# A change to a kernel

A Trainium2 kernel in raw Bass. Each change is traced through the code before it is run; then its result is given, and at the end why.

## The inputs

From the reference program:

~~~python
D_MODEL = 1024
BATCH = 1
SEQ = 256
DEPTH = 2
PLE_DIM = 256
NSA_HEADS = 8
NSA_HEAD_DIM = 64
NSA_GROUPS = 2
NSA_Q_PER_GROUP = NSA_HEADS // NSA_GROUPS
CMP_BLOCK = 32
CMP_STRIDE = 16
CMP_HIDDEN = 4 * NSA_HEAD_DIM
SLC_BLOCK = 64
N_SELECT = 16
WINDOW = 512
Q_BLOCK = 128
RET_HEADS = 4
RET_HEAD_DIM = 128
RET_CHUNK = 128
ROPE_BASE = 10000.0
D_FF = 4 * D_MODEL
EPS = 1e-6
MASK_VALUE = -1e30
FORCE_SCORE = 1e4
NSA_Q_W = NSA_HEADS * NSA_HEAD_DIM
NSA_KV_W = NSA_GROUPS * NSA_HEAD_DIM
NSA_GATE_W = 3 * NSA_HEADS
RET_W = RET_HEADS * RET_HEAD_DIM
IN_SPLITS = (NSA_Q_W, NSA_KV_W, NSA_KV_W, NSA_KV_W, NSA_KV_W, NSA_KV_W, NSA_KV_W, NSA_GATE_W,
             RET_W, RET_W, RET_W, RET_W, D_MODEL, D_MODEL)
D_IN = sum(IN_SPLITS)
N_META = 16
BLOCK = 128
PAD = BLOCK - N_META
ROPE_THETA = 10000.0
NORM_EPS = 1e-6
MASK_VALUE_2 = -1e30
MLA_HEADS = 8
MLA_Q_LORA = 256
MLA_KV_LORA = 128
MLA_NOPE = 64
MLA_ROPE = 32
MLA_V = 64
MLA_QK = MLA_NOPE + MLA_ROPE
SB_HEADS = 8
def setup_inputs(seed=0):
    out = dict(first_inputs(seed))
    for name, value in second_inputs(seed + 1).items():
        if name != "x":
            out[name + "_2"] = value
    return out
def setup_inputs(seed=0):
    import zlib
    import numpy as np
    out = dict(_drawn_inputs(seed))
    spreads = {}
    factors = {'nsa_q_norm': 4.635,
     'nsa_k_norm': 4.069,
     'cmp_pos_k': 8.0,
     'cmp_pos_v': 3.13,
     'norm_ple': 3.335,
     'ln1_g_2': 6.541,
     'mla_cq_norm_g_2': 8.0,
     'mla_ckv_norm_g_2': 8.0,
     'mla_q_norm_g_2': 8.0,
     'mla_k_norm_g_2': 8.0,
     'diff_q_norm_g_2': 8.0,
     'diff_k_norm_g_2': 8.0,
     'diff_lambda_2': 8.0,
     'diff_out_norm_g_2': 8.0,
     'gate_b_2': 8.0,
     'ln2_g_2': 3.762}
    for name, (base, spread) in spreads.items():
        noise = np.random.default_rng([zlib.crc32(name.encode()), seed]).standard_normal(out[name].shape)
        drawn = base * np.exp(spread * noise) if base else spread * noise
        out[name] = __import__('jax').numpy.asarray(drawn.astype(out[name].dtype))
    for name, factor in factors.items():
        out[name] = (out[name] * factor).astype(out[name].dtype)
    return out
~~~

## The kernel

This version passes the check below. Parts that the changes do not touch are left out, as marked.

~~~python
from contextlib import ExitStack
import numpy as np
import concourse.bass as bass
from concourse import mybir
ALU = mybir.AluOpType
ACT = mybir.ActivationFunctionType
F32 = mybir.dt.float32
F32R = mybir.dt.float32r
BF16 = mybir.dt.bfloat16
AX = mybir.AxisListType.X
D, DEPTH, SEQ, META = 1024, 2, 256, 16
KC = D // 128
# ... lines 13 to 16 left out
LAYERS = 2 * DEPTH
ALL = slice(0, 128)
UNIT = 2048
NRAW = NSPL = 3
AHEAD = NSPL - 1
# ... lines 22 to 25 left out
SB_, TB_, YB_ = 3, 5, 7
def unit_columns(u):
    layer = max(n for n in range(LAYERS) if u >= FIRST_UNIT[n])
    place = (layer >= DEPTH, u - FIRST_UNIT[layer])
    return {(False, 5): KC * 24, (True, 7): 1024}.get(place, UNIT)
def const_tables():
# ... lines 32 to 41 left out
    def rotation(size, half, first):
        r = np.zeros((128, 128))
        for base in range(first, size, 2 * half):
            for a in range(half):
# ... lines 46 to 59 stand in the diff
        return (pos[:, None] * inv[None, :].astype(f32)).astype(f32)
    a = angles(64)
    c["cos_diff"] = np.tile(np.cos(a).T, (4, 1))
    c["sin_diff"] = np.tile(np.sin(a).T, (4, 1))
# ... lines 64 to 80 left out
    c["stack"] = np.tile(np.eye(32), (4, 1))
    c["eps"] = np.full((128, 1), EPS)
    c["eps64"], c["eps96"] = np.full((128, 1), 64 * EPS), np.full((128, 1), 96 * EPS)
    order = [*BOTH, *FIRST, *(k for k in c if k not in BOTH + FIRST)]
    return {k: np.ascontiguousarray(c[k], dtype=np.float32) for k in order}
def offsets(sizes):
    at, out = 0, {}
    for name, n in sizes:
        out[name] = (at, n)
# ... lines 90 to 96 stand in the diff
    first, n1 = offsets(sizes(FIRST))
    second, n2 = offsets(sizes([k for k in tables if k not in BOTH + FIRST]))
    at = dict(both)
    at.update({k: (own + a, n) for k, (a, n) in {**first, **second}.items()})
    return at, own, n1, n2
# ... lines 102 to 113 left out
    def __call__(self, event, by=1):
        assert event not in self.at, event
# ... lines 116 to 118 left out
class Engine:
    def __init__(self, queue, step=None):
        self.queue, self.step, self.steps, self.passed = queue, step, 0, {}
    def wait_ge(self, signal, event):
        while event not in signal.at:
            yield
        self.wait_count(signal.sem, signal.at[event])
# ... lines 126 to 129 left out
    def stepped(self):
        self.steps += 1
        return self.step, 1
    def own(self):
        self.wait_count(self.step, self.steps)
class Signals:
    def __init__(self, semaphore):
        self.all = []
        def new(name):
            self.all.append(Signal(semaphore(name)))
# ... lines 140 to 145 stand in the diff
        self.landed = [new(f"landed_{n}") for n in range(NRAW)]
        self.product, self.norm_summed = new("product"), new("norm_summed")
        self.summed, self.turned, self.scored, self.applied = map(new, ("summed", "turned", "scored", "applied"))
        self.rotated, self.gate_turned, self.hidden_turned = map(new, ("rotated", "gate_turned", "hidden_turned"))
        self.pooled, self.suffixed = new("pooled"), new("suffixed")
        self.hi_made, self.evac_s, self.squared, self.h_hi, self.rs_made = map(
# ... lines 152 to 155 left out
        self.lo_made, self.evac_v, self.sums_v, self.h_lo, self.x_done = map(
            new, ("lo_made", "evac_v", "sums_v", "h_lo", "x_done"))
        self.normed, self.maxed, self.factored, self.scaled_v, self.copied_v, self.act_lo_v = map(
            new, ("normed", "maxed", "factored", "scaled_v", "copied_v", "act_lo_v"))
        self.f_lo, self.turned_v, self.cmp_v, self.small_v = map(new, ("f_lo", "turned_v", "cmp_v", "small_v"))
# ... lines 161 to 163 left out
        self.step = {e: semaphore(f"{e}_step") for e in ("tensor", "scalar", "vector", "gpsimd", "sync")}
# ... lines 165 to 170 left out
        self.ps = enter(nc.psum_tensor("ps", [128, 8, 512], F32))
        place = self.place
        self.raw = place("raw_units", NRAW, UNIT)
        self.hi = place("units_hi", NSPL, UNIT, dt=F32R)
        self.lo = place("units_lo", NSPL, UNIT, dt=F32R)
        self.consts = place("consts", self.own0 + max(self.n1, self.n2))
        self.x = place("x_res", KC, TOK2)
        self.h = [place(f"h_{n}", KC, TOK2, dt=F32R) for n in ("hi", "lo")]
        self.sq = place("sq", 2, 512)
        self.tmp = place("tmp", 2, TOK2)
        self.sums = place("sums", TOK2)
# ... lines 182 to 185 left out
        self.params = [place(f"params_{i}", n1 if i < DEPTH else n2) for i in range(LAYERS)]
        self.p_raw = place("p_raw", 2, SEQ)
        stage = self.at
# ... lines 189 to 191 left out
        after = self.at
# ... lines 193 to 201 left out
        self.rn1, self.rot1, self.hid = place("rn1", 512), place("rot1", 2, SEQ), place("hid", 2, 2, 32)
        self.kcmp, self.vcmp = place("kcmp", 16), place("vcmp", 128, parts=16)
        self.rq, self.rk = place("rq", 4, SEQ), place("rk", 4, SEQ)
# ... lines 205 to 220 left out
        after = self.at
# ... lines 222 to 257 left out
    def const(self, name, parts=ALL):
        a, n = self.const_at[name]
        return self.consts[parts, a:a + n]
    def param(self, layer, name, parts=ALL):
# ... lines 262 to 264 left out
        pair = {"h": self.h, "h2": self.h2, "yn": (self.yn_hi, self.yn_lo), "yr": self.h,
                "mix": self.mix1 if layer < DEPTH else self.mix2, "f": self.f1 if layer < DEPTH else self.f,
                "p": self.p, "c": (self.c_hi, self.c_lo), "o": (self.o_hi, self.o_lo),
                "stick": (self.stick_hi, self.stick_lo)}[name]
        return pair
    def gain(self, stage):
        what, layer = stage
        if what == "in":
            return self.start_gains[:, :KC] if layer == 0 else self.param(layer - 1, "g_next")
        return self.param(layer, {"mlp": "g_mlp" if layer < DEPTH else "g_ln2", "ple": "g_ple"}[what])
# ... lines 275 to 287 left out
    def __init__(self, key, unit, act, evac, c=0, kcs=KC, k0=0, form="weights", width=128, tail=0, start=True, stop=True,
                 stage=None, arg=None, by="v", keys=False):
        self.key, self.unit, self.act, self.evac, self.c, self.kcs, self.k0 = key, unit, act, evac, c, kcs, k0
        self.form, self.width, self.tail, self.start, self.stop = form, width, tail, start, stop
        self.stage, self.arg, self.by = stage, arg, by
        self.nt = layer_tokens(act[1]) if keys else query_tokens(act[1])
        self.bank = self.before = None
class Plan:
# ... lines 296 to 299 left out
    def put(self, *slot):
        self.slots.append(slot)
    def flush(self):
        while self.later:
            self.take(self.later.pop(0))
# ... lines 305 to 309 left out
    def chunk(self, stage, k):
        self.put("chunk", stage, k)
        self.later.append(("chunk_lo", stage, k))
# ... lines 313 to 323 left out
        p.before = self.in_bank.get(p.bank)
# ... lines 325 to 327 left out
        before, self.later = self.later, []
# ... lines 329 to 336 left out
        for half in halves:
# ... lines 338 to 349 left out
        for unit in (first, second):
            self.unit_end[unit[-1].unit] = unit[-1].key
        for half in range(2):
# ... lines 353 to 367 left out
    def project(self, key, unit, act, evac, args, kcs=KC, columns=UNIT, width=128, fresh=False, early=False, deferred=None, **how):
# ... lines 369 to 385 left out
        stage, act = ("mlp", layer), ("mix", layer, None)
# ... lines 387 to 391 left out
        stage, act = ("mlp", layer), ("h", layer, ("mlp", layer))
# ... lines 393 to 399 left out
        for pair in range(4):
# ... lines 401 to 415 left out
    def first_layer(self, layer):
        u0 = FIRST_UNIT[layer]
        stage = ("in", layer)
# ... lines 419 to 421 left out
        def normed(key, unit, name, first, **how):
            self.project((key, layer), unit, act, "normed", [(name, first + c, 1.0) for c in range(2)], stage=stage, **how)
        for n in range(4):
            self.w1_to_come.append(("w1_load", layer, n // 2, n % 2))
# ... lines 426 to 431 stand in the diff
        normed("k", u0 + 3, "zk", 0)
        self.put("z_sum", layer, 1)
# ... lines 434 to 491 left out
        for _ in range(2 if len(self.w1_to_come) == 2 else 1):
# ... lines 493 to 514 left out
        for which in range(2):
# ... lines 516 to 530 left out
        stage = ("in", layer)
# ... lines 532 to 535 left out
        def normed(key, unit, name, first, factor=1.0, **how):
# ... lines 537 to 608 left out
        for part in ("cq", "ckv"):
# ... lines 610 to 613 left out
    def attentions(self, layer):
# ... lines 615 to 665 left out
                self.put("diff_norm", layer, waiting.pop(0))
        while waiting:
            self.put("diff_norm", layer, waiting.pop(0))
# ... lines 669 to 682 stand in the diff
            self.second_layer(layer)
        assert self.next_unit == N_UNITS and not self.later
        return self.slots
def release(s, p):
    if p.evac == "residual":
        return [(s.x_done, (p.stage, p.arg))]
# ... lines 689 to 698 left out
def rope_operands(m, layer, which, n):
# ... lines 700 to 703 left out
    v, gain, turned = ((m.dq, "g_dq", m.rot_dq), (m.dk, "g_dk", m.rot_dk))[n // 2]
# ... lines 705 to 709 left out
def wide(z, rows, first=0):
    return z[:, first:].unsqueeze(1).to_broadcast([rows.stop - rows.start, 2, TOK2 - first])
def tensor_program(nc, m, s, plan):
    pe, ps = Engine(nc.tensor, s.step["tensor"]), m.ps
    matmul, transpose = nc.tensor.matmul, nc.tensor.transpose
    free = {b: [] for b in (SB_, SB_ + 1, TB_, TB_ + 1, YB_)}
    def wait_free(*banks):
# ... lines 717 to 727 stand in the diff
            yield from pe.wait_ge(s.h_lo if low else s.h_hi, (of, k))
            if of == ("in", DEPTH):
                yield from pe.wait_ge(s.act_lo_p if low else s.act_hi, "meta")
        elif name == "f":
            yield from pe.wait_ge(s.f_lo if low else s.f_hi, (layer, k))
        elif name == "mix":
            yield from pe.wait_ge(s.act_lo_v if low else s.act_hi, ("mix", layer, k))
        elif name == "o":
            yield from pe.wait_ge(s.act_lo_v if low else s.act_hi, ("o", layer, of, k))
            if of == 0 and first_query(layer) == 0:
                yield from pe.wait_ge(s.act_lo_v if low else s.act_hi, ("o", layer, of, "meta"))
        elif name == "yn":
            for t in range(2):
                yield from pe.wait_ge(s.act_lo_p if low else s.act_hi, ("yn", layer, t))
        else:
            event = (name, layer, k) if name == "c" else (name, layer)
            yield from pe.wait_ge((s.act_lo_v if name == "c" else s.act_lo_p) if low else s.act_hi, event)
    def three_passes(p, u, out, sides, start, stop, event, chunks=None):
        n = p.kcs
        split = (range(n - p.tail), range(n - p.tail, n)) if chunks is None else (chunks,)
# ... lines 748 to 754 stand in the diff
        if event is not None:
            i.then_inc(*s.product(event))
    def weights(u, kcs, low):
        return (m.hi, m.lo)[low][:, u % NSPL, :unit_columns(u)].rearrange("p (k c) -> p k c", k=kcs)
    def operands(p):
        layer, nt = p.act[1], p.nt
        pair = m.act("stick" if p.act[0] == "o" and p.act[2] == 1 else p.act[0], layer)
        width = pair[0].shape[2]
        u, cols = p.unit, slice(p.c * p.width, (p.c + 1) * p.width)
# ... lines 764 to 788 left out
        for chunks in (range(KC - 2), (KC - 2,), (last,)):
# ... lines 790 to 794 left out
    def ff2(p, kb, u):
        f, nt = m.act(*p.act[:2]), p.nt
        cols = slice(p.c * 128, (p.c + 1) * 128)
# ... lines 798 to 804 left out
        for half in range(2):
# ... lines 806 to 823 left out
        for n, (a, _) in enumerate((TILES1 if stage[1] < DEPTH else TILES2) if stage[0] == "in" else ()):
            i = matmul(ps[:, TB_, nt + n:nt + n + 1], m.sums[:, a:a + 128], m.const("ones")[:, 0:1], start=True, stop=True)
        i.then_inc(*s.norm_summed(stage))
        free[TB_] = [(s.rs_made, stage)]
    def nsa_norm(layer, name):
        event = ("nsa", layer, name)
# ... lines 830 to 832 left out
        free[TB_] = [(s.rms_made, event)]
# ... lines 834 to 839 left out
        free[YB_] = [(s.exped, ("gate", layer))]
# ... lines 841 to 868 left out
        free[TB_] = [(s.rms_made, ("kc", layer))]
    def nsa_scores(layer, n, kind, t, br, pair):
        yield from wait_free(SB_, SB_ + 1)
        for event in after_nsa(layer):
# ... lines 873 to 894 left out
    def nsa_turn(layer, n, kind, t, br, pair):
# ... lines 896 to 906 left out
        for b in range(2):
# ... lines 908 to 910 left out
            i.then_inc(*s.turned(("nsa", layer, n, b)))
        free[TB_] = [(s.turned_v, ("nsa", layer, n))]
        free[TB_ + 1] = [(s.copied_s, ("nsa", layer, n))]
    def nsa_apply(layer, n, kind, t, br, pair):
# ... lines 915 to 928 left out
                               m.vtok[:, kc, 128 * br + 64 * g:128 * br + 64 * g + 64], p, start=False, stop=True,
                               skip_group_check=True)
# ... lines 931 to 945 stand in the diff
            for pair in range(2):
                yield from pe.wait_ge(s.normed, ("rope", layer, which, pair))
        matmul(ps[:, SB_, 0:256], m.rk[:, h, 0:128], m.rq[:, h, :], start=True, stop=True)
        i = matmul(ps[:, SB_, 256:384], m.rk[:, h, 128:256], m.rq[:, h, 128:256], start=True, stop=True)
        i.then_inc(*s.scored(("ret", layer, h)))
        free[SB_] = [(s.small_v, ("decayed", layer, h))]
    def ret_turn(layer, n, h):
        a, e = slice(128 * h, 128 * h + 128), m.e1[:, h % 2, :]
        yield from pe.wait_ge(s.small_v, ("decayed", layer, h))
        for half in range(2):
# ... lines 956 to 960 left out
        i.then_inc(*s.applied(("ret", layer, h)))
        free[YB_] = [(s.squared, ("ret", layer, h))]
    def ret_apply(layer, n, h):
        yield from pe.wait_ge(s.squared, ("ret", layer, h))
        yield from wait_free(TB_)
        matmul(ps[:, TB_, :256], m.const("ones"), m.sq[:, h % 2, :256], start=True, stop=True).then_inc(*s.summed(("ret", layer, h)))
        free[TB_] = [(s.rms_made, ("ret", layer, h))]
# ... lines 968 to 980 left out
        free[TB_] = [(s.rms_made, ("latent", layer, part))]
    def key_rope(layer):
        up = slice(64, 96)
# ... lines 984 to 988 left out
        free[YB_] = [(s.small_v, ("kr_sin", layer))]
    def rope_norm(layer, which, n):
        v, rows, ones, _, turned = rope_operands(m, layer, which, n)
        event, nt = ("rope", layer, which, n), TOK2 - rope_first(layer, which, n)
        yield from wait_free(SB_, SB_ + 1)
        yield from pe.wait_ge(s.squared, event)
        for half in range(2):
# ... lines 996 to 1000 left out
        for half in range(2):
            i = matmul(ps[rows, TB_ + half, :nt], turned[rows, :rows.stop], v[:, half, :], start=True, stop=True)
        i.then_inc(*s.rotated(event))
        free[SB_] = free[SB_ + 1] = [(s.rms_made, event)]
        free[TB_] = free[TB_ + 1] = [(s.small_v, ("rope_sin", layer, which, n))]
# ... lines 1006 to 1009 left out
        for half in range(2):
            i = matmul(ps[rows, SB_ + half, :TOK2], m.const("ones", rows)[:, :96], m.ksq[:, half, :], start=True, stop=True)
        i.then_inc(*s.summed(("key", layer, n)))
        free[SB_] = free[SB_ + 1] = [(s.rms_made, ("key", layer, n))]
# ... lines 1014 to 1020 left out
        query, key, _ = softmax_operands(name)
        event = (name, layer, k)
# ... lines 1023 to 1047 left out
        e, _, _, width = softmax_memory(m, name)
        event, rows = (name, layer, k), TILES2[t][1]
# ... lines 1050 to 1067 left out
        _, pt, ptm, width = softmax_memory(m, name)
        _, _, value = softmax_operands(name)
        event, (q0, cols) = (name, layer, k), TILES2[t]
# ... lines 1071 to 1103 left out
        for half, q, k in heads:
            matmul(ps[:, SB_ + half, :SEQ], k[:, META:META + 128], q[:, META:], start=True, stop=True, skip_group_check=True)
        for half, q, k in heads:
            matmul(ps[:, SB_ + half, SEQ:384], k[:, META + 128:], q[:, META + 128:], start=False, stop=True, skip_group_check=True)
        for half, q, k in heads:
            i = matmul(ps[:META, TB_ + half, q0:TOK2], k[:, :META], q[:, q0:], start=True, stop=True, skip_group_check=True)
        i.then_inc(*s.scored(("stick", layer, p)))
    def stick_sums(layer, p):
# ... lines 1112 to 1115 left out
        def add(out, stationary, moving):
            return matmul(out, stationary, moving, start=False, stop=True, skip_group_check=True)
        for half in range(2):
# ... lines 1119 to 1125 left out
        for half in range(2):
# ... lines 1127 to 1129 left out
        for half in range(2):
# ... lines 1131 to 1135 left out
        free[SB_] = free[SB_ + 1] = [(s.exped, ("stick_a", layer, p))]
        free[TB_] = free[TB_ + 1] = [(s.exped, ("stick_b", layer, p))]
# ... lines 1138 to 1146 left out
        for half, v, y in heads:
            matmul(y[:, q0:TOK2], m.sbv[:META, 2, v], m.exm[:, half, q0:], start=True, stop=True, skip_group_check=True)
        for half, v, y in heads:
            matmul(y[:, META:TOK2], m.sbv[:, 0, v], m.ex[:, half, :SEQ], start=False, stop=True, skip_group_check=True)
        for half, v, y in heads:
            i = matmul(y[:, META + 128:TOK2], m.sbv[:, 1, v], m.ex[:, half, SEQ:], start=False, stop=True, skip_group_check=True)
        i.then_inc(*s.applied(("stick", layer, p)))
        free[YB_] = [(s.act_lo_v, ("o", layer, 1, p))]
    def diff_norm(layer, h):
        yield from wait_free(TB_)
        yield from pe.wait_ge(s.squared, ("o", layer, h))
        nt = query_tokens(layer)
        matmul(ps[:, TB_, :nt], m.const("ones"), m.sq[:, h % 2, :nt], start=True, stop=True).then_inc(*s.summed(("o", layer, h)))
# ... lines 1160 to 1166 stand in the diff
        name, _, step = kind.partition("_")
        if kind in do:
            yield from do[kind](*of)
# ... lines 1170 to 1173 left out
def chunk_views(m, stage, k):
    nt, pair = chunk_tokens(stage), m.normed(stage)
    width = pair[0].shape[2]
    return m.x[:, k, TOK2 - nt:], [z[:, k, width - nt:] for z in pair]
# ... lines 1178 to 1183 left out
def scalar_program(nc, m, s, plan):
    act, ps = Engine(nc.scalar, s.step["scalar"]), m.ps
    activation = nc.scalar.activation
    def inverse_rms(dst, sums, dim, factor=1):
        bias = m.const("eps" if factor == 1 else f"eps{factor}", slice(0, sums.shape[0]))
        activation(dst, sums, ACT.Ln, bias=bias, scale=factor / dim).then_inc(*act.stepped())
        act.own()
# ... lines 1191 to 1203 stand in the diff
        n, slot = unit_columns(u) // 2, u % NSPL
        cols = slice(half * n, half * n + n)
        if u >= NSPL:
            yield from act.wait_ge(s.product, plan.unit_end[u - NSPL])
        yield from act.wait_ge(s.landed[u % NRAW], u)
        i = activation(m.hi[:, slot, cols], m.raw[:, u % NRAW, cols], ACT.Copy)
        i.then_inc(*s.hi_made((u, half)))
# ... lines 1211 to 1222 stand in the diff
        activation(squares, x, ACT.Square).then_inc(*s.squared((stage, k)))
        activation(high, x, ACT.Copy, scale=m.gain(stage)[:, k:k + 1]).then_inc(*s.h_hi((stage, k)))
    def norm_sum(stage):
        nt = tokens(stage)
        width = nt
        if stage[0] == "in":
            width += len(TILES1 if stage[1] < DEPTH else TILES2)
# ... lines 1230 to 1239 stand in the diff
        activation(m.causal_b[:, :], m.const("causal_neg"), ACT.Copy).then_inc(*s.copied_s("masks"))
    def evac(p):
        if p.evac == "rows":
            kv = p.arg
            low, up = m.kv_rows[0:64, 2 * kv, :], m.kv_rows[64:128, 2 * kv + 1, :]
            yield from act.wait_ge(s.evac_v, p.key)
            activation(low[:, 257:275], low[:, 256:257].to_broadcast([64, 18]), ACT.Copy)
            activation(up[:, 256:274], up[:, 255:256].to_broadcast([64, 18]), ACT.Copy).then_inc(*s.copied_s(("tail", *p.key)))
            yield from act.wait_ge(s.copied_s, ("tail", *p.key))
            nc.scalar.dma_start(m.kv_rows[64:128, 2 * kv, 1:274], low[:, 2:275]).then_inc(*s.swapped[kv]((p.act[1], 0), 16))
            nc.scalar.dma_start(m.kv_rows[0:64, 2 * kv + 1, 1:274], up[:, 0:273]).then_inc(*s.swapped[kv]((p.act[1], 1), 16))
        elif p.evac == "tokens":
# ... lines 1252 to 1255 left out
            i = activation(dst[:rows, tile, first:first + 256], ps[:rows, p.bank, :256], ACT.Copy,
                           scale=m.rs[:rows, TOK2 + p.c:TOK2 + p.c + 1])
# ... lines 1258 to 1282 left out
    def w1_load(layer, kv, half):
# ... lines 1284 to 1297 left out
        event = ("nsa", layer, name)
# ... lines 1299 to 1325 left out
        event, e = ("nsa", layer, n), m.e1[:, n % 2, :]
# ... lines 1327 to 1333 left out
        negated, sums = (m.small1[:, n % 2, a, :] for a in range(2))
# ... lines 1335 to 1378 left out
        src, event = (m.merge, (layer, k)) if layer < DEPTH else (m.merged, (layer, 2, k))
# ... lines 1380 to 1472 left out
    def softmax_turn(name, layer, k, g, t):
        _, _, ptm, width = softmax_memory(m, name)
        event, cols = (name, layer, k), (64 if t == 2 else 128) * width
# ... lines 1476 to 1479 left out
    def softmax_apply(name, layer, k, g, t):
        event = (name, layer, k)
        meta = ps[:, YB_, :64].rearrange("p (g t) -> p g t", g=4)
# ... lines 1483 to 1485 left out
        if name == "mla":
            src, dst = (meta, m.o_hi[:, :, :META]) if t == 2 else (ps[:, YB_, META:TOK2], m.o_hi[:, g, META:])
# ... lines 1488 to 1506 left out
    def stick_scores(layer, p):
# ... lines 1508 to 1513 left out
        for part, t, z in (("a", m.ex[:, :, :], ps[:, SB_:SB_ + 2, :384]),
                           ("b", m.exm[:, :, q0:], ps[:META, TB_:TB_ + 2, q0:TOK2])):
            activation(t, z, ACT.Abs).then_inc(*act.stepped())
            act.own()
            activation(t, t, ACT.Exp, scale=-1.0).then_inc(*act.stepped())
            act.own()
            i = activation(t, t, ACT.Ln, bias=m.const("ones", slice(0, t.shape[0]))[:, 0:1])
            i.then_inc(*s.logged((part, layer, p)))
# ... lines 1522 to 1527 left out
    def stick_apply(layer, p):
        yield from act.wait_ge(s.applied, ("stick", layer, p))
        q0 = first_query(layer)
        activation(m.stick_hi[:, p, q0:], ps[:, YB_, q0:TOK2], ACT.Copy).then_inc(*s.act_hi(("o", layer, 1, p)))
    def sigmoid2(layer, branch, k):
        v, bias = m.gate2[:, k, first_query(layer):], m.param(layer, "gate_b")[:, KC * branch + k:KC * branch + k + 1]
        yield from act.wait_ge(s.evac_v, ("gate", layer, branch, k // 2, k % 2))
        activation(v, v, ACT.Sigmoid, bias=bias).then_inc(*s.sigmoid((layer, branch, k)))
# ... lines 1536 to 1542 stand in the diff
          "p_split": p_split, "lambda": lambda_, "latent_square": latent_square, "latent_norm": latent_norm,
          "second_gains": second_gains, "rope_square": rope_square, "rope_norm": rope_norm, "key_rope_start": key_rope_start,
          "key_square": key_square, "key_norm": key_norm, "diff_norm": diff_norm, "stick_scores": stick_scores,
          "stick_sums": stick_sums, "stick_apply": stick_apply, "sigmoid2": sigmoid2, "tables": tables}
    yield from begin()
    for kind, *of in plan.slots:
        name, _, step = kind.partition("_")
# ... lines 1550 to 1553 left out
def vector_program(nc, m, s, plan):
    vec, ps = Engine(nc.vector, s.step["vector"]), m.ps
    tt, stt, ts = nc.vector.tensor_tensor, nc.vector.scalar_tensor_tensor, nc.vector.tensor_scalar
    def lo(u, half):
        slot = u % NSPL
        n = unit_columns(u) // 2
        cols = slice(half * n, half * n + n)
        yield from vec.wait_ge(s.hi_made, (u, half))
        i = tt(m.lo[:, slot, cols], m.raw[:, u % NRAW, cols], m.hi[:, slot, cols].bitcast(F32), ALU.subtract)
        i.then_inc(*s.lo_made((u, half)))
    def chunk_lo(stage, k):
        x, (high, low) = chunk_views(m, stage, k)
        nt = chunk_tokens(stage)
        cols = m.sums[:, TOK2 - nt:]
        if k:
            yield from vec.wait_ge(s.squared, (stage, k))
            if k > 1:
# ... lines 1571 to 1583 stand in the diff
        i = nc.vector.reduce_sum(m.sums[:, :META], packed(m.sq).rearrange("p k t -> p t k"), AX)
        i.then_inc(*s.small_v("meta_sums"))
    def normed_place(p):
        name, n, _ = p.arg
# ... lines 1588 to 1594 left out
    def evac(p):
# ... lines 1596 to 1598 left out
        if p.evac == "normed":
# ... lines 1600 to 1602 left out
            if p.arg[0] == "logits":
                yield from vec.wait_ge(s.act_lo_p, "meta")
            i = stt(dst, out[rows], p.arg[2], rs[rows], ALU.mult, ALU.mult)
            i.then_inc(*s.evac_v(p.key))
# ... lines 1607 to 1705 left out
    def nsa_scores(layer, n, kind, t, br, pair):
        event, e = ("nsa", layer, n), m.e1[:, n % 2, :]
        negated, sums, f = (m.small1[:, n % 2, a, :] for a in range(3))
# ... lines 1709 to 1745 left out
        nc.vector.reciprocal(f[:, :heads], sums[:, :heads]).then_inc(*vec.stepped())
# ... lines 1747 to 1752 left out
        tt(ev[:, :mine, :], ev[:, :mine, :], f[:, :mine].unsqueeze(2).to_broadcast([128, mine, seen]), ALU.mult).then_inc(
            *s.scaled_v(event))
    def nsa_turn(layer, n, kind, t, br, pair):
        yield from vec.wait_ge(s.turned, ("nsa", layer, n, 0))
# ... lines 1757 to 1760 left out
        else:
            i = nc.vector.tensor_copy(m.pt1[:, 0, :], ps[:, TB_, :])
# ... lines 1763 to 1774 stand in the diff
    def ret_scores(layer, n, h):
        yield from vec.wait_ge(s.scored, ("ret", layer, h))
        if h >= 2:
            yield from vec.wait_ge(s.applied, ("ret", layer, h - 2))
        i = tt(m.e1[:, h % 2, :384], ps[:, SB_, :384], m.const("decay")[:, 384 * h:384 * h + 384], ALU.mult)
        i.then_inc(*s.small_v(("decayed", layer, h)))
    def ret_apply(layer, n, h):
        v = m.yr[:, h, :]
        yield from vec.wait_ge(s.rms_made, ("ret", layer, h))
        tt(v, v, m.rn1[:, :256], ALU.mult).then_inc(*s.normed(("ret", layer, h)))
    def ret_gate(layer):
        yield from vec.wait_ge(s.small_p, ("rg", layer))
        yield from vec.wait_ge(s.normed, ("ret", layer, 3))
        tt(m.yr[:, :, :], m.yr[:, :, :], m.sig_rg, ALU.mult).then_inc(*s.small_v(("yr", layer)))
    def mix(layer, k):
        src = m.merge if layer < DEPTH else m.merged
        high, low = m.act("mix", layer)
        cols = slice(0 if layer < DEPTH else first_query(layer), None)
# ... lines 1793 to 1806 left out
    def latent_norm(layer, part):
# ... lines 1808 to 1810 left out
        for k in range(first, first + n):
            v, gain = m.c32[:, k, q0:], m.param(layer, f"g_{part}")[:, k - first:k - first + 1]
# ... lines 1813 to 1817 left out
    def rope_norm(layer, which, n):
        v, rows, _, gain, _ = rope_operands(m, layer, which, n)
        cos, sin = (m.const(f"{c}_{'mla' if which == 'mq' else 'diff'}", rows) for c in ("cos", "sin"))
# ... lines 1821 to 1833 left out
    def key_rope_start(layer):
        up = slice(64, 96)
# ... lines 1836 to 1852 left out
    def softmax_scores(name, layer, k, g, t):
# ... lines 1854 to 1882 left out
        negated, sums, f = (m.small2[:rows, k % 2, c, :2] for c in range(3))
# ... lines 1884 to 1895 left out
    def softmax_turn(name, layer, k, g, t):
        if t == 2:
            return
        _, pt, _, width = softmax_memory(m, name)
        event = (name, layer, k)
        dst, src = (z.rearrange("p (s k c) -> p s k c", s=2, k=2)[:, :width, :t + 1, :] for z in (pt, ps[:, TB_, :]))
# ... lines 1902 to 1905 left out
    def softmax_apply(name, layer, k, g, t):
        if name == "mla" and t != 1:
            part = "meta" if t == 2 else g
            if t == 2:
                src, places = ps[:, YB_, :64].rearrange("p (g t) -> p g t", g=4), (ALL, slice(None), slice(0, META))
            else:
                src, places = ps[:, YB_, META:TOK2], (ALL, g, slice(META, TOK2))
# ... lines 1913 to 1915 left out
    def diff_norm(layer, h):
# ... lines 1917 to 1919 left out
        stt(v, v, m.g_out[:, :], m.rn2[:, 0, q0:], ALU.mult, ALU.mult).then_inc(*s.normed(("o", layer, h)))
        yield from vec.wait_ge(s.act_hi, ("o", layer, 2, h))
        tt(m.o_lo[:, h, q0:], v, m.o_hi[:, h, q0:].bitcast(F32), ALU.subtract).then_inc(*s.act_lo_v(("o", layer, 2, h)))
    def stick_scores(layer, p):
        sp, spm = m.sp[:, :, :384], m.spm
        yield from vec.wait_ge(s.logged, ("a", layer, p))
        stt(sp, ps[:, SB_:SB_ + 2, :384], 0.0, m.ex[:, :, :], ALU.max, ALU.add).then_inc(*vec.stepped())
# ... lines 1927 to 1935 left out
        stt(spm, ps[:META, TB_:TB_ + 2, :TOK2], 0.0, m.exm, ALU.max, ALU.add).then_inc(*vec.stepped())
        first = spm[:, :, :META]
        strict = m.const("strict_01", slice(0, META))[:, :META].unsqueeze(1).to_broadcast([META, 2, META])
        vec.own()
        tt(first, first, strict, ALU.mult).then_inc(*s.small_v(("keep_b", layer, p)))
    def stick_apply(layer, p):
        yield from vec.wait_ge(s.act_hi, ("o", layer, 1, p))
# ... lines 1943 to 1949 stand in the diff
          "rope_norm": rope_norm, "key_rope_start": key_rope_start, "key_rope": key_rope, "key_norm": key_norm, "diff_norm": diff_norm,
          "stick_scores": stick_scores, "stick_apply": stick_apply}
    for kind, *of in plan.slots:
        name, _, step = kind.partition("_")
        if kind in do:
# ... lines 1955 to 1957 left out
def gpsimd_program(nc, m, s, plan):
    pool = Engine(nc.gpsimd, s.step["gpsimd"])
    tt, ts = nc.gpsimd.tensor_tensor, nc.gpsimd.tensor_scalar
    def start_meta():
        yield from pool.wait_ge(s.act_hi, "meta")
        i = tt(m.h[1][:, :, :META], packed(m.tmp), m.h[0][:, :, :META].bitcast(F32), ALU.subtract)
        i.then_inc(*s.act_lo_p("meta"))
    def z_sum(layer, kv):
        yield from pool.wait_ge(s.params_in, "params")
        yield from pool.wait_ge(s.swapped[kv], (layer, 1))
        pos = m.param(layer, "pos_v" if kv else "pos_k")[:, 8:16].unsqueeze(2).to_broadcast([128, 8, 16])
        for g in range(2):
            places = m.z32[:, kv, :].rearrange("p (c g n) -> p c g n", c=16, g=2)[:, 8:16, g, :]
            src = m.kv_rows[:, 2 * kv + g, 17:273].rearrange("p (n c two) -> p c n two", c=8, two=2)[:, :, :, 0]
# ... lines 1972 to 1989 left out
    def nsa_apply(layer, n, kind, t, br, pair):
        if kind == "keys" and br == 1 and pair == t:
            cols = slice(128 * t, 128 * t + 128)
# ... lines 1993 to 2005 left out
    def second_gains(layer):
        yield from pool.wait_ge(s.second_in, "consts")
# ... lines 2008 to 2014 left out
    do = {"start_meta": start_meta, "z_sum": z_sum, "nsa_hidden": nsa_hidden,
          "nsa_scores": nsa_scores, "nsa_apply": nsa_apply, "ret_gate": ret_gate, "p_split": p_split,
          "second_gains": second_gains}
    for kind, *of in plan.slots:
        if kind in do:
# ... lines 2020 to 2031 stand in the diff
        yield from sp.wait_ge(s.x_done, (("in", LAYERS), k))
        nc.sync.dma_start(m.out[:, k, :], m.x[:, k, META:]).then_inc(*s.stored(k, 16))
    yield from sp.wait_ge(s.stored, KC - 1)
def build(nc, ins, out):
    with ExitStack() as stack:
        m = Memory(nc, stack.enter_context)
        m.ins, m.out = ins, out
        s = Signals(lambda name: stack.enter_context(nc.semaphore(name)))
# ... lines 2040 to 2052 left out
def _first_units(a, i):
    w = a["w_in"][i]
    at = np.cumsum([0, 512, 128, 128, 128, 128, 128, 128, 24, 512, 512, 512, 512, 1024, 1024])
    q, kc, vc, ks, vs, kw, vw, gate, rq, rk, rv, rg, ma, mb = (w[:, at[n]:at[n + 1]] for n in range(14))
# ... lines 2057 to 2062 left out
    up = a["w_up_nsa"][i].reshape(2, 4, 64, D).transpose(1, 0, 2, 3).reshape(512, D)
# ... lines 2064 to 2081 left out
def _second_units(a, i):
    w = a["w_in_2"][i]
    at = np.cumsum([0, 256, 128, 32, 512, 512, 512, 512, 512, 512, 3 * D])
    cq, ckv, kr, sq, sk, sv, dq, dk, dv, gates = (w[:, at[n]:at[n + 1]] for n in range(10))
# ... lines 2086 to 2144 left out
~~~

## The check

Each version is built for the chip and then run in the instruction-level simulator with its race detector on. The run must end, and the outputs must be finite and agree with the reference within bounds. A version can fail by a data race, a semaphore race, a deadlock, NaN or inf, wrong values, a read of memory that it has not written, or a refusal by the build. The simulator fills memory that was never written with NaN and refuses most reads of bytes that still belong to an earlier tile. The race detector takes semaphore waits and drains, with what follows from them, as order. Queue order serves between TensorE's matmuls and transposes, except in the row-tile case below; on another engine it does not order a compute instruction's write after an earlier compute instruction's read, whatever the distance. It also counts as data races, when nothing orders them, two engines on one PSUM bank and 32-partition quadrant, reads included; two matmuls from different row tiles of one tiling mode into one bank and quadrant; and two Pool instructions in which different Q7 cores both read or both write the same 16 partitions, the cores being counted from each operand's start partition. A wait on an engine's compute instruction covers its earlier compute instructions. Most reads of SBUF or PSUM bytes last written under another tensor's name are refused, padding included.

## Change 1, to the kernel above

~~~diff
--- before.py
+++ after.py
@@ -46,14 +46,13 @@
                 r[base + half + a, base + a] = -1.0
                 r[base + a, base + half + a] = 1.0
         return r
-    c["rot_ret"] = rotation(128, 64, 0)
     c["rot_diff"] = rotation(128, 32, 0)
     c["rot_mla"] = rotation(96, 16, 64)
     f32 = np.float32
     inv = f32(10000.0) ** (-np.arange(64, dtype=f32) / f32(64))
     ang = (np.arange(SEQ, dtype=f32)[:, None] * inv[None, :]).astype(f32)
     c["cos_ret"] = np.tile(np.cos(ang).T, (2, 1))
-    c["sin_ret"] = np.tile(np.sin(ang).T, (2, 1))
+    c["sin_ret"] = np.concatenate([np.sin(ang).T, -np.sin(ang).T])
     pos = np.arange(TOK2, dtype=f32)
     def angles(d):
         inv = np.exp(f32(-np.log(10000.0)) * (f32(2.0) * np.arange(d // 2, dtype=f32) / f32(d)))
@@ -90,7 +89,7 @@
         at += n
     return out, at
 BOTH = ("ident", "ones", "blk64", "causal_neg", "eps", "eps64", "eps96")
-FIRST = ("rot_ret", "cos_ret", "sin_ret", "decay", "cmp_neg", "cmp_01", "stack")
+FIRST = ("cos_ret", "sin_ret", "decay", "cmp_neg", "cmp_01", "stack")
 def const_places(tables):
     sizes = lambda names: [(k, tables[k].shape[1]) for k in names]
     both, own = offsets(sizes(BOTH))
@@ -140,6 +139,7 @@
             return self.all[-1]
         self.x_in, self.gains_in, self.both_in, self.first_in, self.second_in = map(
             new, ("x_in", "gains_in", "both_in", "first_in", "second_in"))
+        self.meta_in, self.x_up_in = new("meta_in"), new("x_up_in")
         self.params_in, self.p_in, self.stored = new("params_in"), new("p_in"), new("stored")
         self.w1_in = [new(f"w1_in_{n}") for n in range(4)]
         self.swapped = [new(f"swapped_{n}") for n in range(2)]
@@ -426,6 +426,8 @@
         self.opening([Product(("kv", layer, c), u0, act, "rows", c=c, arg=c, stage=stage) for c in range(2)],
                      [Product(("q01", layer, c), u0 + 1, act, "normed", c=c, arg=("zq", c, 1.0), stage=stage) for c in range(2)])
         self.load_w1()
+        if layer == 0:
+            self.put("start_meta")
         normed("q23", u0 + 2, "zq", 2)
         self.put("z_sum", layer, 0)
         self.load_w1()
@@ -669,14 +671,14 @@
         self.finished = 3
     def program(self):
         for k in range(KC):
-            self.chunk(("in", 0), k)
-            self.flush()
-        for _ in range(AHEAD):
+            self.put("first_chunk", k)
+        squares = (range(3), range(3, KC))
+        for unit in range(AHEAD):
             self.split(0)
-            self.flush()
             self.split(1)
             self.flush()
-        self.put("start_meta")
+            for k in squares[unit]:
+                self.put("first_square", k)
         for layer in range(DEPTH):
             self.first_layer(layer)
         for layer in range(DEPTH, LAYERS):
@@ -717,11 +719,11 @@
         for b in banks:
             for signal, event in free[b]:
                 yield from pe.wait_ge(signal, event)
-    def wait_weights(u, low):
+    def wait_weights(u, low, half=1):
         if low:
-            yield from pe.wait_ge(s.lo_made, (u, 1))
+            yield from pe.wait_ge(s.lo_made, (u, half))
         else:
-            yield from pe.wait_ge(s.hi_made, (u, 1))
+            yield from pe.wait_ge(s.hi_made, (u, half))
     def wait_act(act, k, low):
         name, layer, of = act
         if name in ("h", "h2"):
@@ -748,7 +750,7 @@
         passes = [(part, k) for ks in split for part in range(3) for k in ks]
         for at, (part, k) in enumerate(passes):
             stationary, moving, chunk = sides(k, int(part == 1), int(part == 2))
-            yield from wait_weights(u, part == 1)
+            yield from wait_weights(u, part == 1, 1 if chunks is None else 2 * k // n)
             yield from wait_act(p.act, chunk, part == 2)
             i = matmul(out, stationary, moving, start=start and at == 0, stop=stop and at == len(passes) - 1,
                        skip_group_check=True)
@@ -931,15 +933,6 @@
         i.then_inc(*s.applied(("nsa", layer, n)))
         if kind == "keys" and br == 1 and pair == t:
             free[YB_] = [(s.copied_s, ("yn", layer, t))]
-    def rope(layer, which, pair):
-        r, name = ((m.rq, "rq"), (m.rk, "rk"))[which]
-        yield from pe.wait_ge(s.first_in, "consts")
-        for c in range(2):
-            yield from pe.wait_ge(s.evac_v, (f"{name}{pair}", layer, c))
-        yield from wait_free(TB_)
-        v = r[:, 2 * pair:2 * pair + 2, :].rearrange("p a t -> p (a t)")
-        matmul(ps[:, TB_, :], m.const("rot_ret"), v, start=True, stop=True).then_inc(*s.rotated(("ret", layer, which, pair)))
-        free[TB_] = [(s.small_v, ("rope_sin", layer, which, pair))]
     def ret_scores(layer, n, h):
         yield from wait_free(SB_, SB_ + 1)
         for which in range(2):
@@ -1160,7 +1153,7 @@
         free[TB_] = [(s.rms_made, ("o", layer, h))]
     do = {"product": product, "opening": opening, "ff2": ff2, "compress": compress, "nsa_norm": nsa_norm, "nsa_gate": nsa_gate,
           "nsa_hidden": nsa_hidden, "nsa_second": nsa_second, "nsa_kc": nsa_kc, "nsa_scores": nsa_scores, "nsa_turn": nsa_turn,
-          "nsa_apply": nsa_apply, "rope": rope, "ret_scores": ret_scores, "ret_turn": ret_turn, "ret_apply": ret_apply,
+          "nsa_apply": nsa_apply, "ret_scores": ret_scores, "ret_turn": ret_turn, "ret_apply": ret_apply,
           "lambda": lambda_, "latent_norm": latent_norm, "key_rope": key_rope, "rope_norm": rope_norm, "key_norm": key_norm,
           "stick_scores": stick_scores, "stick_sums": stick_sums, "stick_apply": stick_apply, "diff_norm": diff_norm}
     for kind, *of in plan.slots:
@@ -1191,13 +1184,7 @@
         return activation(dst, dst, ACT.Exp, scale=-0.5)
     def begin():
         nc.scalar.dma_start(m.start_gains[:, :], m.ins["start_gains"]).then_inc(*s.gains_in("gains", 16))
-        nc.scalar.dma_start(m.x[:, :, :META], m.ins["meta"]).then_inc(*s.both_in("meta", 16))
         nc.scalar.dma_start(m.consts[:, :m.own0], m.ins["consts"][:, :m.own0]).then_inc(*s.both_in("both", 16))
-        for layer in range(LAYERS):
-            src = m.ins["params1" if layer < DEPTH else "params2"][layer % DEPTH]
-            event = "params" if layer == LAYERS - 1 else ("params", layer)
-            nc.scalar.dma_start(m.params[layer][:, :], src).then_inc(*s.params_in(event, 16))
-        nc.scalar.dma_start(m.p_raw[:, :, :], m.ins["p"][0]).then_inc(*s.p_in(0, 16))
         nc.scalar.preload_act_table_set("natural_log_exp_and_others")
         yield
     def hi(u, half):
@@ -1211,12 +1198,8 @@
     def chunk(stage, k):
         x, (high, _) = chunk_views(m, stage, k)
         nt = chunk_tokens(stage)
-        if stage == ("in", 0):
-            yield from act.wait_ge(s.x_in, "x")
-            yield from act.wait_ge(s.gains_in, "gains")
-        else:
-            yield from act.wait_ge(s.params_in, "params")
-            yield from act.wait_ge(s.x_done, (stage, k))
+        yield from act.wait_ge(s.params_in, "params")
+        yield from act.wait_ge(s.x_done, (stage, k))
         if k >= 3:
             yield from act.wait_ge(s.sums_v, (stage, k - 2))
         squares = m.sq[:, k % 2, :nt] if k else m.sums[:, TOK2 - nt:]
@@ -1230,10 +1213,23 @@
         yield from act.wait_ge(s.both_in, "both")
         yield from act.wait_ge(s.norm_summed, stage)
         inverse_rms(m.rs[:, TOK2 - nt:TOK2 - nt + width], ps[:, TB_, :width], D).then_inc(*s.rs_made(stage))
+    def first_chunk(k):
+        stage = ("in", 0)
+        yield from act.wait_ge(s.x_up_in if k >= 4 else s.x_in, "x")
+        yield from act.wait_ge(s.gains_in, "gains")
+        high = chunk_views(m, stage, k)[1][0]
+        i = activation(high, m.x[:, k, META:], ACT.Copy, scale=m.gain(stage)[:, k:k + 1])
+        i.then_inc(*s.h_hi((stage, k)))
+    def first_square(k):
+        stage = ("in", 0)
+        if k >= 3:
+            yield from act.wait_ge(s.sums_v, (stage, k - 2))
+        squares = m.sq[:, k % 2, :SEQ] if k else m.sums[:, META:]
+        activation(squares, m.x[:, k, META:], ACT.Square).then_inc(*s.squared((stage, k)))
     def start_meta():
         yield from act.wait_ge(s.small_v, "meta_scaled")
         activation(m.h[0][:, :, :META], packed(m.tmp), ACT.Copy).then_inc(*s.act_hi("meta"))
-        yield from act.wait_ge(s.both_in, "both")
+        yield from act.wait_ge(s.meta_in, "meta")
         yield from act.wait_ge(s.sums_v, (("in", 0), KC - 1))
         activation(packed(m.sq), m.x[:, :, :META], ACT.Square).then_inc(*s.squared("meta"))
         activation(m.ident_b[:, :], m.const("ident"), ACT.Copy)
@@ -1536,7 +1532,7 @@
     def tables():
         nc.scalar.preload_act_table_set("natural_log_exp_and_others")
         yield
-    do = {"hi": hi, "chunk": chunk, "norm_sum": norm_sum, "start_meta": start_meta, "evac": evac, "w1_load": w1_load,
+    do = {"hi": hi, "chunk": chunk, "first_chunk": first_chunk, "first_square": first_square, "norm_sum": norm_sum, "start_meta": start_meta, "evac": evac, "w1_load": w1_load,
           "compress": compress, "nsa_square": nsa_square, "nsa_norm": nsa_norm, "nsa_gate": nsa_gate, "nsa_hidden": nsa_hidden,
           "nsa_second": nsa_second, "nsa_kc": nsa_kc, "nsa_scores": nsa_scores, "nsa_turn": nsa_turn, "nsa_apply": nsa_apply,
           "ret_turn": ret_turn, "ret_apply": ret_apply, "sigmoid": sigmoid, "ret_gate": ret_gate, "mix": mix,
@@ -1571,13 +1567,25 @@
                 yield from vec.wait_ge(s.sums_v, (stage, k - 1))
             tt(cols, cols, m.sq[:, k % 2, :nt], ALU.add).then_inc(*s.sums_v((stage, k)))
         yield from vec.wait_ge(s.h_hi, (stage, k))
-        if stage != ("in", 0):
-            yield from vec.wait_ge(s.params_in, "params")
+        yield from vec.wait_ge(s.params_in, "params")
         i = stt(low, x, m.gain(stage)[:, k:k + 1], high.bitcast(F32), ALU.mult, ALU.subtract)
         i.then_inc(*s.h_lo((stage, k)))
+    def first_chunk(k):
+        stage = ("in", 0)
+        high, low = chunk_views(m, stage, k)[1]
+        yield from vec.wait_ge(s.h_hi, (stage, k))
+        i = stt(low, m.x[:, k, META:], m.gain(stage)[:, k:k + 1], high.bitcast(F32), ALU.mult, ALU.subtract)
+        i.then_inc(*s.h_lo((stage, k)))
+    def first_square(k):
+        stage, cols = ("in", 0), m.sums[:, META:]
+        if k:
+            yield from vec.wait_ge(s.squared, (stage, k))
+            if k > 1:
+                yield from vec.wait_ge(s.sums_v, (stage, k - 1))
+            tt(cols, cols, m.sq[:, k % 2, :SEQ], ALU.add).then_inc(*s.sums_v((stage, k)))
     def start_meta():
         gains = m.start_gains[:, KC:].unsqueeze(2).to_broadcast([128, KC, META])
-        yield from vec.wait_ge(s.both_in, "both")
+        yield from vec.wait_ge(s.meta_in, "meta")
         yield from vec.wait_ge(s.gains_in, "gains")
         tt(packed(m.tmp), m.x[:, :, :META], gains, ALU.mult).then_inc(*s.small_v("meta_scaled"))
         yield from vec.wait_ge(s.squared, "meta")
@@ -1763,12 +1771,16 @@
         i.then_inc(*s.turned_v(("nsa", layer, n)))
     def rope(layer, which, pair):
         v = (m.rq, m.rk)[which][:, 2 * pair:2 * pair + 2, :]
-        cos, sin = (m.const(c).unsqueeze(1).to_broadcast([128, 2, SEQ]) for c in ("cos_ret", "sin_ret"))
-        yield from vec.wait_ge(s.rotated, ("ret", layer, which, pair))
+        cos = m.const("cos_ret").unsqueeze(1).to_broadcast([128, 2, SEQ])
+        sin = m.const("sin_ret").unsqueeze(1).to_broadcast([128, 2, SEQ])
+        yield from vec.wait_ge(s.first_in, "consts")
+        for c in range(2):
+            yield from vec.wait_ge(s.evac_v, (f"{('rq', 'rk')[which]}{pair}", layer, c))
         if which or pair:
             yield from vec.wait_ge(s.normed, ("rope", layer, which if pair else 0, 1 - pair))
-        turned = ps[:, TB_, :].rearrange("p (a t) -> p a t", a=2)
-        tt(m.rot1[:, :, :], turned, sin, ALU.mult).then_inc(*s.small_v(("rope_sin", layer, which, pair)))
+        low, up = slice(0, 64), slice(64, 128)
+        tt(m.rot1[low, :, :], v[up], sin[up], ALU.mult)
+        tt(m.rot1[up, :, :], v[low], sin[low], ALU.mult)
         tt(v, v, cos, ALU.mult).then_inc(*vec.stepped())
         vec.own()
         tt(v, v, m.rot1[:, :, :], ALU.add).then_inc(*s.normed(("rope", layer, which, pair)))
@@ -1943,7 +1955,7 @@
         q0 = first_query(layer)
         i = tt(m.stick_lo[:, p, q0:], ps[:, YB_, q0:TOK2], m.stick_hi[:, p, q0:].bitcast(F32), ALU.subtract)
         i.then_inc(*s.act_lo_v(("o", layer, 1, p)))
-    do = {"lo": lo, "chunk_lo": chunk_lo, "start_meta": start_meta, "evac": evac, "f_lo": f_lo,
+    do = {"lo": lo, "chunk_lo": chunk_lo, "first_chunk": first_chunk, "first_square": first_square, "start_meta": start_meta, "evac": evac, "f_lo": f_lo,
           "gate_end": gate_end, "z_sum": z_sum, "nsa_hidden": nsa_hidden, "nsa_norm": nsa_norm, "nsa_gate": nsa_gate, "nsa_kc": nsa_kc,
           "nsa_scores": nsa_scores, "nsa_turn": nsa_turn, "rope": rope, "ret_scores": ret_scores, "ret_apply": ret_apply,
           "ret_gate": ret_gate, "mix": mix, "lambda_start": lambda_start, "lambda": lambda_, "latent_norm": latent_norm,
@@ -2020,12 +2032,20 @@
             yield from do[kind](*of)
 def sync_program(nc, m, s, plan):
     sp = Engine(nc.sync)
-    nc.sync.dma_start(m.x[:, :, META:], m.ins["x"]).then_inc(*s.x_in("x", 16))
+    for signal, ks in ((s.x_in, slice(0, 4)), (s.x_up_in, slice(4, 8))):
+        nc.sync.dma_start(m.x[:, ks, META:], m.ins["x"][:, ks]).then_inc(*signal("x", 16))
     for u in range(N_UNITS):
         if u >= NRAW:
             yield from sp.wait_ge(s.lo_made, (u - NRAW, 1))
         nc.sync.dma_start(m.raw[:, u % NRAW, :], m.ins["stream"][u]).then_inc(*s.landed[u % NRAW](u, 16))
         if u == NRAW - 1:
+            nc.sync.dma_start(m.x[:, :, :META], m.ins["meta"]).then_inc(*s.meta_in("meta", 16))
+            for layer in range(LAYERS):
+                src = m.ins["params1" if layer < DEPTH else "params2"][layer % DEPTH]
+                event = "params" if layer == LAYERS - 1 else ("params", layer)
+                nc.sync.dma_start(m.params[layer][:, :], src).then_inc(*s.params_in(event, 16))
+        if u == NRAW + 2:
+            nc.sync.dma_start(m.p_raw[:, :, :], m.ins["p"][0]).then_inc(*s.p_in(0, 16))
             own = slice(m.own0, m.own0 + m.n1)
             nc.sync.dma_start(m.consts[:, own], m.ins["consts"][:, own]).then_inc(*s.first_in("consts", 16))
     for k in range(KC):
~~~

### Trace

1. Hunks in order.
- Tables: `rot_ret` goes, and `sin_ret` becomes [sin; -sin] of 64 rows each. `FIRST` loses `rot_ret`.
- Signals: `meta_in` and `x_up_in` are new.
- Plan: `start_meta` moves after layer 0's `opening`. `first_chunk` 0..7 comes first, and `first_square` (0..2, then 3..7) follows the two unit splits.
- TensorE: `wait_weights` takes a half. `three_passes` asks for half `2*k//n` when `chunks` is given. `rope` is removed, with its `first_in`, `evac_v` and TB_ waits.
- ScalarE: three kinds of DMA leave `begin`. `chunk` loses its special case. `first_chunk` and `first_square` are added, and `start_meta` waits `meta_in`.
- VectorE: the same two stages are added, and `rope` writes `m.rot1` by two half-partition multiplies read from `v`.
- Sync: x comes in two DMAs; meta and params follow unit 2; `p_raw` and the first constants follow unit 5.

2. Does the new sine table give the same rotation? The old matrix had `r[half+a, a] = -1` and `r[a, half+a] = 1`. With `out = r.T @ v`, low rows are -v[up] and up rows are v[low], both times sin. The new code has `rot1[low] = v[up]*sin[up]` with `sin[up] = -sin`, and `rot1[up] = v[low]*sin[low]` with +sin. The values agree for all 64 rows of each half. The shape is (128, 256), as before.

3. Are the operands legal? In the first multiply both SBUF inputs start at partition 64 and the output at 0. In the second both inputs start at 0 and the output at 64. The Trainium skill's VectorE page warns of two SBUF inputs that start in different quadrants; here each pair shares one. All are F32 in SBUF, of shape [64, 2, 256].

4. x loads. `first_chunk(0..3)` waits `x_in` and 4..7 waits `x_up_in`; the DMAs carry `slice(0, 4)` and `slice(4, 8)` on separate semaphores, so each 16 means its own DMA. VectorE reads x after `h_hi`, which follows those waits. `first_square` reads x on ScalarE after all eight chunks there, so the data has landed.

5. Squares. k=0 writes `m.sums`, k=1 writes sq slot 1, and k=2 slot 0. k=3 reuses slot 1 after `sums_v` 1, and k=7 reuses it after `sums_v` 5. VectorE k=1 waits `squared` 1, which covers ScalarE's write of sums at k=0. k=2 waits `sums_v` 1, and k=7 waits 6. Both rings are ordered.

6. Can the new start order lock? ScalarE does eight copies, unit 0's `hi` halves, squares 0..2, unit 1's halves, and squares 3..7. VectorE walks the same slots. ScalarE's square 3 waits VectorE's sum 1, which needs only square 1 and the unit 0 and 1 `lo` work before it; those follow earlier `hi` slots. No cycle is visible.

7. Halved weight waits. For the opening n is 8, so k=0..3 asks half 0 and k=4..7 half 1. A unit has 2048 columns as 8 by 256, so half 0's columns 0..1023 are exactly k=0..3. Where `chunks` is None the wait stays on half 1. The bytes match the waits.

8. `start_meta` and the semaphores. VectorE waits `meta_in` and `gains_in` before reading `m.x[:, :, :META]`. ScalarE waits `meta_in` and `sums_v` 7 before rewriting sq. `both_in` now carries one event of 16 with one producer. Its neighbours inside `opening` and the users of `tmp` are partly left out. Nothing printed conflicts.

9. Sync order. At u=5 the queue waits `lo_made` (2, 1), then issues unit 5, p and the constants. Unit 2 is split ahead of its product, and meta and params went out at u=2 with no wait beforehand. `rope` needs unit 5 or later in the printed order of loads, so no printed line closes a cycle. The exact slot of the rope units is left out.

10. Now the waits lost with TensorE's `rope`. The old reader of `v` for the turn was a matmul, and VectorE waited `rotated` before `tt(v, v, cos, ALU.mult)`, so the matmul's read of `v` was finished before the write. The new readers are two VectorE instructions:
`tt(m.rot1[low, :, :], v[up], sin[up], ALU.mult)`
`tt(m.rot1[up, :, :], v[low], sin[low], ALU.mult)`
and directly behind them stands `tt(v, v, cos, ALU.mult).then_inc(*vec.stepped())`.

11. Is that write of `v` ordered after the two reads? Take layer 0, which=0, pair=0: v is `m.rq[:, 0:2, :]`. Instruction A reads partitions 64..127 of it, B reads 0..63, and C writes all 128 partitions of the same 512 elements. A and B carry no increment, and no wait stands between A, B and C. `vec.own()` comes after C. The entry waits (`first_in`, `evac_v`) precede A. The check says queue order on an engine other than TensorE does not order a compute instruction's write after an earlier compute instruction's read, whatever the distance. The A/C and B/C pairs are therefore unordered write-after-read conflicts.

12. Could some other line order them? The `if which or pair` wait on `normed` concerns the previous trip and also precedes A. It protects `rot1` and shows that same-engine reuse is waited for elsewhere. The last trip, which=1 and pair=1, has the same three adjacent instructions on `m.rk[:, 2:4, :]`. Nothing closes the pair on any trip.

13. The other hazards in `rope`. The final add reads `rot1` and `v` after `own()`, which waits C and covers A and B. TensorE's `ret_scores` waits `normed` for each pair. The TB_ free entry removed with `rope` leaves no stale reader, as VectorE no longer reads that bank there. These hold.

14. Weighing: startup, halves and DMA moves hold in the printed lines, and the arithmetic of the turn is right. The unordered overwrite of `v` is present on every schedule, first met in layer 0's first `rope`. On finite data the values may well come out right, but the race detector should report C against A. The forecast is a data race.

Verdict before the run: it fails with a data race (chance of passing: 5 in 100).

### Result

The version failed with a data race.

~~~text
RaceCondition: Single-core race (core 0)
WRITE(rq_90) without proper synchronization with prior op READ(rq_90) which is DVE instruction #142, but this WRITE is only synchronized with DVE instructions through #137.
Prior Instruction I-1872 : DVE TensorTensor wait:S[evac_v]>=11 out=[dt.float32@rot1_86_set:[[512, 64], [1, 512]]] in=[dt.float32@rq_90_set+65536:[[1024, 64], [1, 512]], dt.float32@consts_52_set+170947:[[2659, 64], [0, 2], [1, 256]]] op=AluOpType.mult 
Current Instruction I-1874 : DVE TensorTensor out=[dt.float32@rq_90_set:[[1024, 128], [1, 512]]] in=[dt.float32@rq_90_set:[[1024, 128], [1, 512]], dt.float32@consts_52_set+515:[[2659, 128], [0, 2], [1, 256]]] op=AluOpType.mult  update:S[vector_step]++1
~~~

## Trying a fix

Step 11 found this fault: I-1872, DVE #142, is its A, reading `m.rq` from partition 64 (65536 = 64 * 1024); I-1874 is C, ordered only through #137. An increment on B, waited for before C, covers A and B on all four trips.

~~~diff
--- before.py
+++ after.py
@@ -1781,5 +1781,6 @@
         low, up = slice(0, 64), slice(64, 128)
         tt(m.rot1[low, :, :], v[up], sin[up], ALU.mult)
-        tt(m.rot1[up, :, :], v[low], sin[low], ALU.mult)
+        tt(m.rot1[up, :, :], v[low], sin[low], ALU.mult).then_inc(*vec.stepped())
+        vec.own()
         tt(v, v, cos, ALU.mult).then_inc(*vec.stepped())
         vec.own()
~~~

The wait for B's step also covers the earlier A, so C overwrites `v` only after both reads. C keeps its own step, one count higher, and the add still waits for it. VectorE alone raises and awaits these counts here, so no cycle arises. No memory is added. The remaining risk is a later race hidden by this one, likely in left-out users of `m.tmp` or `m.sq`; the startup had already run past its printed waits. Chance of passing: 85 in 100.

The patched version passed the check.

The pass confirms the cure: the overwrite of `v` follows both reads by a counted wait, with no order beyond what the check asks. It gives up no part of the change. By the model told below, a chip would hold the overwrite anyway, so there the added wait serves the check. "All four trips" holds for each layer. The feared later race did not show. The patched version was not run on a chip. No other printed place shows the same slip.

## Why change 1 failed

The check's rule decides: outside TensorE, queue order does not order a compute instruction's write after an earlier compute instruction's read. Before the change, VectorE's wait on `rotated` protected `v`.

On a chip, the Trainium skill's VectorE page models a hold when an output's start quadrant differs from the last SBUF output's. The second multiply starts at partition 64, the overwrite at 0, so by that model it waits and only the checker objects (not run).

The trace in hindsight. The forecast was right. Steps 10 and 11 decided it. Step 14's place, "layer 0's first `rope`", fits the message, whose operand is `rq` with no column offset. The message names only the first read against the write; the second pair of step 11 is not named but follows from the same lines. Recounting finds one slip that does not touch the forecast: step 6 puts unit 1's `lo` work before VectorE's sum 1, but `program` places `first_square` 0..2 before unit 1's split, so of the `lo` work likely only unit 0's stands before sum 1, behind the eight `first_chunk` slots. Its conclusion, that no cycle is visible, is unchanged. Step 9's "`rope` needs unit 5 or later" rests on left-out lines, as does part of step 8. The pass of the patched version, which keeps the start order, the half waits and the moved DMAs, settles those doubts for the simulator, though no run tested any of these hunks alone.

To carry over. When a matmul that read a buffer is replaced by instructions of another engine that read it before that engine overwrites it, at whatever distance, check that a wait or a drain orders the overwrite after the last such read, because the removed cross-engine wait also ordered that write.
